# A change to a kernel

A Trainium2 kernel in raw Bass. Each change is traced through the code before it is run; then its result is given, and at the end why.

## The inputs

From the reference program:

~~~python
D_MODEL = 2048
BATCH = 1
SEQ = 256
DEPTH = 2
GRID_W = 64
HEAD_DIM = 128
A_HEADS = 8
A_KV_HEADS = 2
B_HEADS = 4
B_Q_LORA = 512
B_KV_LORA = 256
B_NOPE = 128
B_ROPE = 64
B_V = 128
C_HEADS = 4
WIN_ROWS = 8
WIN_COLS = 16
D_MIX = A_HEADS * HEAD_DIM + B_HEADS * B_V + C_HEADS * HEAD_DIM
Q_BLOCK = 128
ROPE_THETA = 10000.0
NORM_EPS = 1e-6
IN_SPLITS = (
    A_HEADS * HEAD_DIM,
    A_KV_HEADS * HEAD_DIM,
    A_KV_HEADS * HEAD_DIM,
    A_HEADS * HEAD_DIM,
    B_Q_LORA,
    B_KV_LORA,
    B_ROPE,
    B_HEADS * B_V,
    C_HEADS * HEAD_DIM,
    C_HEADS * HEAD_DIM,
    C_HEADS * HEAD_DIM,
    C_HEADS * HEAD_DIM,
)
D_IN = sum(IN_SPLITS)
DEPTH_2 = 1
MIX_WIDTH = D_MODEL
NSA_HEAD_DIM = 64
NSA_HEADS = (MIX_WIDTH // 2) // NSA_HEAD_DIM
NSA_KV_HEADS = max(1, NSA_HEADS // 4)
NSA_GROUP = NSA_HEADS // NSA_KV_HEADS
NSA_WIDTH = NSA_HEADS * NSA_HEAD_DIM
NSA_KV_WIDTH = NSA_KV_HEADS * NSA_HEAD_DIM
CMP_LEN = 32
CMP_STRIDE = 16
CMP_HIDDEN = 128
EPS = 1e-6
def setup_inputs(seed=0):
    out = dict(first_inputs(seed))
    for name, value in second_inputs(seed + 1).items():
        if name != "x":
            out[name + "_2"] = value
    return out
def setup_inputs(seed=0):
    import zlib
    import numpy as np
    out = dict(_drawn_inputs(seed))
    spreads = {}
    factors = {'b_q_norm': 2.673,
     'b_ada_2': 7.85,
     'g_norm_mix_2': 8.0,
     'g_norm_ffn_2': 26.553,
     'g_norm_final_2': 8.058,
     'cmp_pe_k_2': 8.0,
     'cmp_pe_v_2': 43.693,
     'cmp_k_w1_2': 3.299,
     'cmp_k_w2_2': 3.147,
     'g_nsa_out_2': 64.0,
     'g_ret_out_2': 8.0,
     'peer_u_2': 2.669}
    for name, (base, spread) in spreads.items():
        noise = np.random.default_rng([zlib.crc32(name.encode()), seed]).standard_normal(out[name].shape)
        drawn = base * np.exp(spread * noise) if base else spread * noise
        out[name] = __import__('jax').numpy.asarray(drawn.astype(out[name].dtype))
    for name, factor in factors.items():
        out[name] = (out[name] * factor).astype(out[name].dtype)
    return out
~~~

## The kernel

This version passes the check below. Parts that the changes do not touch are left out, as marked.

~~~python
from contextlib import ExitStack
import numpy as np
import concourse.bass as bass
from concourse import mybir
P = 128
F32 = mybir.dt.float32
F32R = mybir.dt.float32r
F16 = mybir.dt.float16
U32 = mybir.dt.uint32
ALU = mybir.AluOpType
ACT = mybir.ActivationFunctionType
AX = mybir.AxisListType.X
SEQ, DM = 256, 2048
T = SEQ // P
KD = DM // P
LAYERS = 2
HD = 128
GRID = 64
EPS = 1e-6
MASKED = -1e30
NSA_HEADS, NSA_D = 16, 64
CMP_LEN, CMP_STRIDE = 32, 16
NCMP = (SEQ - CMP_LEN) // CMP_STRIDE + 1
RET_HEADS = 8
PEER_HEADS, KEYS, TOPK = 8, 128, 16
PAIRS = PEER_HEADS * TOPK
MODS = 6
R = 4
UNIT = 2048
TM_G, FM_G, LAT_G, WO_G = 6, 6, 1, 4
LAYER_G = TM_G + FM_G + LAT_G + WO_G
TM2_G, FM2_G, CMP_G, WQ_G = 3, 10, 1, 4
G_TM2 = LAYERS * LAYER_G
G_FM2 = G_TM2 + TM2_G
G_CMP = G_FM2 + 4
G_WO2 = G_FM2 + FM2_G + CMP_G
G_WQ = G_WO2 + WO_G
G_EXP = G_WQ + WQ_G
PARTS = 4
PART = KEYS // PARTS
PART_G = PART // R
EXPERT_ORDER = ("U0", "U1", "V0", "U2", "V1", "U3", "V2", "V3")
G_OF = {name: G_EXP + i * PART_G for i, name in enumerate(EXPERT_ORDER)}
HALVED = "V2"
BANK_ORDER = ((0, 0), (0, 1), (1, 0), (0, 2), (0, 3), (1, 1), (1, 2), (1, 3))
PASS_G = PART_G // 2
GROUPS = G_EXP + len(EXPERT_ORDER) * PART_G
BATCH = 8
assert SEQ // BATCH == PART
ADA_UNIT = DM // 2
ADA_UNITS = MODS * KD * 2
ADA_TM, ADA_FM, ADA_ATT, ADA_WO = 22, 18, 2, 16
ADA_LAYER = ADA_TM + ADA_FM + ADA_ATT + ADA_WO
ADA_TM2, ADA_FM2, ADA_NSA, ADA_WO2 = 16, 38, 2, 20
A_TM2 = LAYERS * ADA_LAYER
A_FM2 = A_TM2 + ADA_TM2
A_NSA = A_FM2 + ADA_FM2
A_WO2 = A_NSA + ADA_NSA
assert A_WO2 + ADA_WO2 == ADA_UNITS
MOD_ORDER = (0, 1, 2, 5, 3, 4)
SHIFT_MIX, SCALE_MIX, GATE_MIX, GATE_FFN, SHIFT_FFN, SCALE_FFN = range(MODS)
MOD_CUTS = (0, KD * 2, A_WO2 // 2, ADA_UNITS // 2)
A_Q, A_K, A_V, B_CQ, C_V, B_CKV, B_KR, TM_W = 0, 1024, 1280, 1536, 2048, 2560, 2816, 3072
QK_HEADS = 10
ROUNDS = 8
PLACE = (3, 2, 0, 1)
# ... lines 67 to 73 stand in the diff
V_S, V_W, V_R, TM2_W = 0, 256, 512, 1536
NQ, KC, VC, KS, KW, RQ, RK, RG, FM2_C = 0, 8, 10, 12, 14, 16, 24, 32, 40
NGATE = 3 * NSA_HEADS
CMP_CHUNK = (G_CMP - G_FM2) * R
def fm2_unit(chunk):
    late = chunk - CMP_CHUNK
    if late < 2:
        return G_FM2 + chunk // R, chunk % R
    if late < 4:
        return G_CMP + 1, late - 2
    return G_FM2 + chunk // R + 1, chunk % R
SMALL = {}
_at = 0
for _name, _n in (("ident", P), ("one", 1), ("pow", 32), ("g_pre", 4 * KD), ("b_qn", 2 * 4), ("b_kvn", 2 * 2),
                  ("b_ada", MODS * KD), ("iota", P)):
    SMALL[_name] = (_at, _n)
    _at += _n
SMALL_W = _at
CONST1 = {}
_at = 0
for _name, _n in (("cos", T * 128), ("sin", T * 128), ("cos_b", T * 64), ("sin_b", T * 64),
                  ("g_qk", LAYERS * 2 * 128), ("nbr", SEQ)):
    CONST1[_name] = (_at, _n)
    _at += _n
CONST1_W = _at
CONST2 = {}
_at = 0
for _name, _n in (("dist", 3 * P), ("g_nsa", 8), ("g_ret", 8), ("cmp_bias", NSA_HEADS * T * NCMP), ("w_gate", KD * NGATE),
                  ("row_ok", T), ("w2k", P), ("w2v", NSA_D), ("pe", 2 * CMP_LEN), ("own", 8)):
    CONST2[_name] = (_at, _n)
    _at += _n
CONST2_W = _at
DECAY_W = RET_HEADS * 3 * P
SLOPES = np.exp2(-8.0 * (np.arange(NSA_HEADS, dtype=np.float32) + 1.0) / NSA_HEADS).astype(np.float32)
def nsa_chunk(h):
    g, r = h // 4, h % 4
    return (g // 2) * 4 + r, g % 2
def blocks(unit, cols):
    if cols == 512:
        return unit
    return unit.rearrange("p (k c) -> p k c", c=512)[:, :, 0:cols]
FM_SLOTS = FM_G * R
FM_MODS = [()] * 11 + [(0,), (1, 2), (3,), (4, 5), (6,), (7, 8), (9,), (10, 11), (12,), (13, 14), (15,), (16,), (17,)]
assert len(FM_MODS) == FM_SLOTS and sum(map(len, FM_MODS)) == ADA_FM
class Steps:
    def __init__(self, eng, sem):
        self.eng, self.sem, self.base, self.n = eng, sem, 0, 0
    def region(self, base):
        self.base, self.n = base, 0
    def __call__(self, ins):
        ins.then_inc(self.sem, 1)
        self.n += 1
    def done(self):
        self.eng.wait_ge(self.sem, self.base + self.n)
HH = 4672
WH = HH + 2 * KD * SEQ
WL = WH + 2 * UNIT
ACTS = WL + 2 * UNIT
# ... lines 132 to 134 left out
def block(nc, stream, ada, cond, small, const1, const2, decays, keys, nbr_bias, g_post, g_final, x, out):
# ... lines 136 to 140 left out
    with ctx:
# ... lines 142 to 169 left out
        ps = ctx.enter_context(nc.psum_tensor("ps", [P, 8, 512], F32))
# ... lines 171 to 264 left out
        gw = area(144, T, NGATE, buf=stat)
# ... lines 266 to 278 left out
        unit_done = sem("unit_done")
# ... lines 280 to 289 left out
        tm_free, fm_free = sem("tm_free"), sem("fm_free")
# ... lines 291 to 300 left out
        t_full, pt_done, pv_full, o_done = sem("t_full"), sem("pt_done"), sem("pv_full"), sem("o_done")
        s_masked = sem("s_masked")
# ... lines 303 to 321 left out
        hi_done, lo_done = sem("hi_done"), sem("lo_done")
# ... lines 323 to 334 left out
        TM_N = TM_G + WO_G
        N_TM2 = LAYERS * TM_N
# ... lines 337 to 343 left out
        def _(sp):
# ... lines 345 to 348 left out
                cols = slice(half * (DM // 2), (half + 1) * (DM // 2))
                sp.dma_start(X[:, 1, cols], x[0, P:2 * P, cols]).then_inc(x_load[1 + half], 16)
            sp.dma_start(crow, cond.rearrange("p (a b) -> p a b", a=2)).then_inc(cond_ready, 16)
            for s in range(1, R):
                sp.dma_start(ring[:, s, :], stream[s]).then_inc(w_ready[s], 16)
            def refill(g):
                for s in range(R):
                    sp.wait_ge(lo_done, g * R + (s + 1 - R))
                    sp.dma_start(ring[:, s, :], stream[g * R + s]).then_inc(w_ready[s], 16)
            with sp.Fori(1, G_CMP + 1) as g:
                refill(g)
            for g in (G_CMP + 1, G_CMP + 2):
                for s in range(R):
                    if s < 2:
                        sp.wait_ge(lo_done, g * R + (s + 1 - R))
                    else:
                        sp.wait_ge(unit_done, g * R + (s + 1 - R))
                    sp.dma_start(ring[:, s, :], stream[g * R + s]).then_inc(w_ready[s], 16)
            with sp.Fori(G_CMP + 3, G_WO2) as g:
                refill(g)
            for s in range(R):
                if s < 2:
                    sp.wait_ge(n_t, s + 1)
                else:
                    sp.wait_ge(lo_done, G_WO2 * R + (s + 1 - R))
                sp.dma_start(ring[:, s, :], stream[G_WO2 * R + s]).then_inc(w_ready[s], 16)
            with sp.Fori(G_WO2 + 1, GROUPS) as g:
                refill(g)
            sp.wait_ge(unit_done, G_OF["V3"] * R)
            sp.dma_start(gfin, g_final).then_inc(gfin_ready, 16)
            for j in range(4):
                t, half = j // 2, j % 2
                cols = slice(half * (DM // 2), (half + 1) * (DM // 2))
                sp.wait_ge(fin_ready, j + 1)
                sp.dma_start(out[0, t * P:(t + 1) * P, cols], X[:, t, cols]).then_inc(out_done, 16)
            sp.wait_ge(out_done, 16 * 4)
        @blk.tensor
        def _(pe):
            mm = pe.matmul
            def unit(g, s):
                pe.wait_ge(w_ready[s], 16 * (g + 1))
            def settle():
                pe.sem_inc(pe_passed, 1)
            def keep_awake(n, bank):
                for _ in range(n):
                    mm(ps[:, bank, 0:P], ident, ident, start=True, stop=True)
            def split(g, c):
                pe.wait_ge(lo_done, g * R + (c + 1))
            def operand_part(use, part):
                pe.wait_ge(hl_done, use * 4 + (part + 1))
                settle()
            def norm_part(l, part):
                pe.wait_ge(nl_done, l * 8 + 2 * (part + 1))
                settle()
            def rows_slice(g, s, pair, cols, place, first, end):
                for n in range(first, end):
                    t, kk, j = n // 12, n // 3 % 4, n % 3
                    tok, w, k = slice(t * P, (t + 1) * P), slice(kk * 512, kk * 512 + cols), 4 * place[s] + kk
                    lhs, rhs = ((hh, wh), (hh, wl), (hl, wh))[j]
# ... lines 408 to 414 stand in the diff
                    if s == 1:
                        for norm, part in rest:
                            transposed(norm, part)
                    if between is not None and s:
                        between(s)
                    if s or not begun:
                        if use is not None:
                            operand_part(use, s)
# ... lines 423 to 429 stand in the diff
                pe.wait_ge(fm_free, n + free)
                if halves is None:
                    pe.wait_ge(hi_done, g * R + (c + 1))
                else:
                    pe.wait_ge(hi_half, halves)
                for k in range(KD):
                    if halves is not None and k == KD // 2:
                        pe.wait_ge(hi_done, g * R + (c + 1))
                    if use is not None and k % 4 == 0:
                        operand_part(use, k // 4)
                    mm(ps[:, 4 + c, :], wh[:, c % 2, k * P:(k + 1) * P], hhl[:, k, :, :].rearrange("p a b -> p (a b)"),
                       start=(k == 0), stop=False, skip_group_check=True)
                if halves is None:
                    split(g, c)
                else:
                    pe.wait_ge(lo_half, halves)
                for k in range(KD):
                    if halves is not None and k == KD // 2:
                        split(g, c)
                        settle()
                    last = mm(ps[:, 4 + c, 0:SEQ], wl[:, c % 2, k * P:(k + 1) * P], hh[:, k, :], start=False,
                              stop=(k == KD - 1), skip_group_check=True)
                last.then_inc(unit_done, 1)
            def prenorm(i, banks):
                for b in range(8):
                    if b % 2 == 0:
                        pe.wait_ge(xn_done, i * 8 + (b + 2))
                    for kk in range(2):
                        k = 2 * b + kk
                        for t in range(T):
                            last = pe.transpose(ps[:, banks[b], kk * SEQ + t * P:kk * SEQ + (t + 1) * P],
                                                Xn[:, t, k * P:(k + 1) * P], ident)
                    last.then_inc(ht_full, 1)
            def transposed(i, part, banks=T_BANKS):
                pe.wait_ge(xn_done, i * 8 + 2 * (part + 1))
                for b in (2 * part, 2 * part + 1):
                    for kk in range(2):
                        k = 2 * b + kk
                        for t in range(T):
                            last = pe.transpose(ps[:, banks[b], kk * SEQ + t * P:kk * SEQ + (t + 1) * P],
                                                Xn[:, t, k * P:(k + 1) * P], ident)
                    last.then_inc(ht_full, 1)
            pe.wait_ge(small_ready, 16)
            with pe.Fori(0, LAYERS) as l:
                for part in range(3):
                    transposed(l, part)
                for i in range(TM_G - 2):
                    rows_group(l * LAYER_G + i, l * TM_N + i, i % 2, layer=None if i else l, rest=() if i else ((l, 3),))
                for p, cols in ((0, 512), (1, TM_END)):
                    rows_group(l * LAYER_G + (TM_G - 2 + p), l * TM_N + (TM_G - 2 + p), p, cols)
                with pe.Fori(0, FM_G) as i:
                    for c in range(R):
                        up(l * LAYER_G + i + TM_G, c, l * FM_C + i * R + c)
                pe.wait_ge(qk_ready, 2 * (l + 1))
                for b in range(5):
                    if b == 4:
                        pe.wait_ge(fm_free, (l + 1) * FM_C + R)
                    for half in range(2):
                        for t in range(T):
# ... lines 489 to 500 left out
                def scores(j):
                    i, pair = j // 2, 2 * (j % 2)
                    for hh2 in range(2):
                        h = pair + hh2
                        for t in range(T):
                            o = ps[:, pair + hh2, t * SEQ:(t + 1) * SEQ]
                            q = slice(t * P, (t + 1) * P)
                            if i < 2:
                                last = mm(o, qkT[:, 4 * i + h, q], qkT[:, 8 + i, :], start=True, stop=True)
                            elif i == 2:
                                mm(o, qn_heads[:, h // 2, h % 2, q], knT[:, h, :], start=True, stop=False)
                                last = mm(o, qp_heads[0:64, h // 2, h % 2, q], kpT[0:64, :], start=False, stop=True)
                            else:
                                last = mm(o, PF[:, C_Q + h, q], PF[:, C_K + h, :], start=True, stop=True)
                    last.then_inc(s_full, 1)
                pe.wait_ge(tr_done, 5 * (l + 1))
                scores(0)
                scores(1)
                gl = l * LAYER_G + TM_G + FM_G
                pe.wait_ge(lt_done, 6 * (l + 1))
                settle()
                unit(gl, 0)
                for c in range(4):
                    for k in range(4):
                        last = mm(ps[:, 4 + c // 2, (c % 2) * SEQ:(c % 2 + 1) * SEQ],
                                  ring[:, 0, k * 512 + c * P:k * 512 + (c + 1) * P], cqT[:, k, :],
                                  start=(k == 0), stop=(k == 3))
                last.then_inc(unit_done, 1)
                unit(gl, 1)
                for t in range(T):
                    for k in range(4):
                        last = mm(ps[:, 6, t * 256:(t + 1) * 256], cqT[:, k, t * P:(t + 1) * P],
                                  ring[:, 1, k * 256:(k + 1) * 256], start=(k == 0), stop=(k == 3))
                last.then_inc(unit_done, 1)
                for t in range(T):
                    last = pe.transpose(ps[0:64, 7, t * P:(t + 1) * P], krot[:, 0, t, :], ident)
                last.then_inc(kpe_full, 1)
                pe.wait_ge(lat_done, 3 * l + 1)
                settle()
                unit(gl, 2)
                for c in range(4):
                    for k in range(2):
                        last = mm(ps[:, 4 + c // 2, (c % 2) * SEQ:(c % 2 + 1) * SEQ],
                                  ring[:, 2, k * 1024 + c * P:k * 1024 + (c + 1) * P], ckvT[:, k, :],
                                  start=(k == 0), stop=(k == 1))
                last.then_inc(unit_done, 1)
                pe.wait_ge(qpe_ready, l + 1)
                pe.wait_ge(kpe_done, l + 1)
                settle()
                unit(gl, 3)
                for t in range(T):
                    for k in range(2):
                        last = mm(ps[:, 6 + t, :], ckvT[:, k, t * P:(t + 1) * P],
                                  ring[:, 2, k * 1024 + 512:(k + 1) * 1024], start=(k == 0), stop=(k == 1))
                last.then_inc(unit_done, 1)
                pe.wait_ge(lat_done, 3 * l + 2)
                settle()
                pe.wait_ge(exp_done, ROUNDS * l + 2)
                settle()
                for h in range(4):
                    for t in range(T):
                        last = pe.transpose(ps[0:64, 2 + h // 2, (h % 2) * SEQ + t * P:(h % 2) * SEQ + (t + 1) * P],
                                            qpe[:, t, h, :], ident)
                last.then_inc(qpt_full, 1)
# ... lines 565 to 570 stand in the diff
                            for t in range(T):
# ... lines 572 to 584 stand in the diff
                            pe.wait_ge(qpt_done, l + 1)
                            settle()
                        scores(j + 2)
                    pe.wait_ge(pt_done, ROUNDS * l + (j + 1))
                    if j == 0:
                        pe.wait_ge(lat_done, 3 * l + 3)
                        settle()
                    if j >= 2:
                        pe.wait_ge(o_done, ROUNDS * l + (j - 1))
                    for hh2 in range(2):
                        h = pair + hh2
                        for kt in range(T):
                            v = (PT[:, kt, A_V + i * HD:A_V + (i + 1) * HD] if i < 2 else
                                 vB[:, kt, h * HD:(h + 1) * HD] if i == 2 else
                                 PT[:, kt, C_V + h * HD:C_V + (h + 1) * HD])
                            last = mm(ps[:, 6 + buf, hh2 * SEQ:(hh2 + 1) * SEQ], v, probT[buf][:, hh2, kt, :],
# ... lines 601 to 607 stand in the diff
                settle()
                for k in range(4 * part, 4 * part + 4):
                    for t in range(T):
                        last = mm(ps[:, 3 + 4 * t, 0:NGATE], hT[:, k, t * P:(t + 1) * P],
                                  c2("w_gate", KD, NGATE)[:, k, :], start=(k == 0), stop=(k == KD - 1))
                if part == 3:
                    last.then_inc(gates_full, 1)
            def between_first(s):
                if s < 3:
                    transposed(LAYERS, s + 1, TM2_BANKS)
                gates(s)
            transposed(LAYERS, 0, TM2_BANKS)
            transposed(LAYERS, 1, TM2_BANKS)
            pe.wait_ge(c2_ready, 16)
            gates(0)
            for i in range(TM2_G):
                if i == 1:
                    pe.wait_ge(gw_done, 1)
                rows_group(G_TM2 + i, N_TM2 + i, i % 2, use=None if i else LAYERS, between=None if i else between_first)
            def compress(w):
                pe.wait_ge(cin_done, w + 1)
                for u in range(2):
                    unit(G_CMP + w, 2 + u)
                    for j in range(16):
                        last = mm(ps[:, w, 0:4 * NCMP], ring[:, 2 + u, j * P:(j + 1) * P],
                                  cmp_in[w][:, :, 16 * u + j, :], start=(u == 0 and j == 0), stop=(u == 1 and j == 15))
                    last.then_inc(unit_done, 1)
            def compressed_keys():
                pe.wait_ge(hid_done, 1)
                mm(ps[:, 2, 0:4 * NCMP], c2("w2k"), hid[:, 0:4 * NCMP], start=True, stop=True).then_inc(kc_full, 1)
            def compressed_values():
                pe.wait_ge(hid_done, 2)
                for q in range(4):
                    last = mm(ps[0:8 * NCMP, 3, q * NSA_D:(q + 1) * NSA_D], hid_heads[:, q].rearrange("p a b -> p (a b)"),
                              c2("w2v"), start=True, stop=True)
                last.then_inc(kc_full, 1)
            def compressed_scores():
                pe.wait_ge(kc_done, 2)
                for t in range(T):
                    for c in range(8):
                        at = (t * 8 + c) * 2 * NCMP
                        last = mm(ps[:, 0, at:at + 2 * NCMP], PF2[:, NQ + c, t * P:(t + 1) * P],
                                  kcz.rearrange("p (f g) n -> p g f n", g=2)[:, c // 4, :, 0:NCMP], start=True, stop=True)
                last.then_inc(cs_full, 1)
            def compressed_transposes():
                pe.wait_ge(ce_done, 1)
                for j in range(2 * T):
                    last = pe.transpose(ps[0:8 * NCMP, 1, j * P:(j + 1) * P],
                                        cprob[:, 8 * j:8 * j + 8, :].rearrange("p a b -> p (a b)"), ident)
                last.then_inc(ct_full, 1)
            def compressed_outputs():
                pe.wait_ge(ct_done, 1)
                pe.wait_ge(vown_done, 1)
                for j in range(2 * T):
                    last = mm(ps[:, j, :], cprobT[0:8 * NCMP, j, :],
                              vown[0:8 * NCMP, j % 2].rearrange("p a b -> p (a b)"), start=True, stop=True)
                last.then_inc(cpv_full, 1)
            def up2(chunk, free=1):
# ... lines 666 to 712 left out
            for i in range(8):
# ... lines 714 to 724 left out
                elif i == 6:
# ... lines 726 to 786 left out
            for i in range(WO_G):
                rows_group(G_WO2 + i, N_WO2 + i, i % 2, use=None if i else LAYERS + 1, after_first=None if i else retained_rows)
# ... lines 789 to 794 left out
            pe.wait_ge(tm_free, N_WO2 + WO_G + 1)
# ... lines 796 to 805 left out
            def up_quarter(q):
# ... lines 807 to 811 left out
                elif q > 1:
# ... lines 813 to 825 left out
            def down(g, c, first, last_unit, halved=False, free=None):
                split(g, c)
# ... lines 828 to 839 left out
                last.then_inc(unit_done, 1)
# ... lines 841 to 855 left out
            def down_last(g):
                split(g, R - 1)
                b = (R - 1) % 2
                for n, (t, d) in enumerate(BANK_ORDER):
# ... lines 860 to 863 left out
                    last.then_inc(y_ready if n < 7 else unit_done, 1)
            def down_ends(g):
# ... lines 866 to 872 left out
                split(g, R - 2)
                for d in range(4):
                    bank(R - 2, 0, d)
                split(g, R - 1)
# ... lines 877 to 881 left out
            def down_half_last(g, c, p):
                split(g, c)
                for t in range(T):
# ... lines 885 to 891 left out
                    last.then_inc(unit_done if t else half_ready, 1)
            def down_half_unit(g, c, p, first, free=None):
                split(g, c)
# ... lines 895 to 904 left out
                last.then_inc(unit_done, 1)
# ... lines 906 to 929 left out
            for j in range(WQ_G * R):
                up(G_WQ + j // R, j % R, N_WQ + j, use=None if j else LAYERS + 2)
# ... lines 932 to 962 left out
        def _(act):
# ... lines 964 to 972 left out
            def prenorm(i, use, scale, shift, banks, weights=None):
                for part in range(4):
# ... lines 975 to 983 left out
                    act.wait_ge(ht_act, KD * (use - LAYERS) // 4 + 2 * (part + 1))
                    act.wait_ge(ht_dve, KD * (use - LAYERS) // 4 + 2 * (part + 1))
# ... lines 986 to 991 left out
            def high(g, c, free=False, cols=512, after=None):
                act.wait_ge(w_ready[c], 16 * (g + 1))
                if not free:
                    act.wait_ge(unit_done, g * R + (c - 1) if after is None else after)
                return f(blocks(wh[:, c % 2, :], cols), blocks(ring[:, c, :], cols), ACT.Copy)
            def next_high_halves(g, c):
                g, c = g + (c + 1) // R, (c + 1) % R
                act.wait_ge(unit_done, g * R + (c - 1))
# ... lines 1000 to 1006 left out
            def rows_slots(dst, g, col, pair, free=False, cols=512, after=512):
                for c in range(R):
                    next_high(g, c, free and c == 0, cols if c < R - 1 else after)
                rows_out(dst, g, col, pair, cols)
            def rows_out(dst, g, col, pair, cols=512):
                act.wait_ge(unit_done, g * R + R)
                f(dst[:, :, bass.ds(col, cols)], ps[:, 2 * pair:2 * pair + 2, 0:cols], ACT.Copy).then_inc(tm_free, 1)
            def half_out(dst, g, c, chunk):
                act.wait_ge(unit_done, g * R + (c + 1))
# ... lines 1016 to 1022 left out
            for l in range(LAYERS):
# ... lines 1024 to 1040 left out
                for i in range(1, TM_G - 2):
                    rows_slots(PT, l * LAYER_G + i, i * 512, i % 2)
                g = l * LAYER_G + (TM_G - 2)
                rows_slots(PT, g, (TM_G - 2) * 512, 0, after=TM_END)
                rows_slots(PT, g + 1, (TM_G - 1) * 512, 1, cols=TM_END)
                for j in range(FM_C - 1):
                    next_high(l * LAYER_G + (TM_G + j // R), j % R)
                    if j:
                        half_out(PF, l * LAYER_G + (TM_G + (j - 1) // R), (j - 1) % R, j - 1)
                    if 2 <= j < GATE_CHUNKS + 2:
                        shape(PF, l * FM_C + (j - 2), j - 2, ACT.Silu)
                for j in (FM_C - 2, FM_C - 1):
                    half_out(PF, l * LAYER_G + (TM_G + j // R), j % R, j)
# ... lines 1054 to 1056 left out
                def exps(j):
                    i, buf = j // 2, j % 2
                    act.wait_ge(nb_done, ROUNDS * l + (j + 1))
# ... lines 1060 to 1067 left out
                def transposed_out(j):
                    act.wait_ge(t_full, ROUNDS * l + (j + 1))
# ... lines 1070 to 1072 left out
                gl = l * LAYER_G + TM_G + FM_G
                act.wait_ge(unit_done, gl * R + 1)
                f(qnT, ps[:, 4:6, :], ACT.Copy).then_inc(lat_done, 1)
                act.wait_ge(unit_done, gl * R + 3)
                f(knT, ps[:, 4:6, :], ACT.Copy).then_inc(lat_done, 1)
                act.wait_ge(unit_done, gl * R + 4)
                f(vB, ps[:, 6:8, :], ACT.Copy).then_inc(lat_done, 1)
                act.sem_inc(hi_done, R)
                gw0 = l * LAYER_G + (TM_G + FM_G + LAT_G)
                def high_heads(part):
                    at = 4 * PLACE[part]
                    f(hh[:, at:at + 4, :], OT[:, 4 * part:4 * part + 4, :], ACT.Copy).then_inc(hh_done, 1)
                for j in range(ROUNDS):
                    if j == 2:
                        high(gw0, 0).then_inc(hi_done, 1)
                    if j < ROUNDS - 2:
                        if j < ROUNDS - 3:
                            transposed_out(j)
                        if j == ROUNDS - 4:
                            transposed_out(j + 1)
                        if j == 2:
                            act.wait_ge(o_done, ROUNDS * l + 2)
                            act.sem_inc(act_passed, 1)
                            high_heads(0)
                        elif j == 3:
                            next_high(gw0, 0)
                        exps(j + 2)
                act.wait_ge(o_done, ROUNDS * l + 4)
                act.sem_inc(act_passed, 1)
                high_heads(1)
                act.wait_ge(t_full, ROUNDS * (l + 1))
                f(probT[1], ps[:, 4:6, :], ACT.Copy).then_inc(pt_done, 1)
                act.wait_ge(o_done, ROUNDS * l + 6)
                high_heads(2)
                act.wait_ge(o_done, ROUNDS * (l + 1))
                high_heads(3)
                for i in range(WO_G):
                    g = l * LAYER_G + (TM_G + FM_G + LAT_G + i)
                    for c in range(R):
                        if i or c:
                            next_high(g, c)
                        if i and c == 0:
                            act.wait_ge(tm_free, l * TM_N + (TM_G + i + 2))
# ... lines 1116 to 1120 left out
                        elif i and c == 2:
# ... lines 1122 to 1128 left out
                act.wait_ge(unit_done, g * R + R)
                for t in range(T):
                    if t:
                        act.wait_ge(yg_done, 5 * l + 4)
                    f(lsquares[:, t, 0:512], ps[:, 2 + t, :], ACT.Square,
                      accum_out=ypart[:, t, WO_G - 1:WO_G]).then_inc(tm_free if t else ylast_sq, 1)
# ... lines 1135 to 1143 left out
            f(gw, ps[:, 3:8:4, 0:NGATE], ACT.Sigmoid).then_inc(gw_done, 1)
# ... lines 1145 to 1160 left out
            for j in range(FM2_C):
# ... lines 1162 to 1165 left out
                if j == CMP_CHUNK + 2:
                    act.wait_ge(unit_done, G_CMP * R + R)
                    f(hid[:, 0:4 * NCMP], ps[:, 0, 0:4 * NCMP], ACT.Gelu_apprx_tanh).then_inc(hid_done, 1)
                elif j == CMP_CHUNK + 4:
                    act.wait_ge(unit_done, (G_CMP + 1) * R + R)
                    f(hid_heads, ps[:, 1, 0:4 * NCMP].rearrange("p (q n) -> p q n", q=4).unsqueeze(2).to_broadcast([P, 4, 8, NCMP]),
                      ACT.Gelu_apprx_tanh).then_inc(hid_done, 1)
                elif j == CMP_CHUNK + 6:
# ... lines 1174 to 1180 left out
                elif j == FM2_C - 2:
                    nexps(1, 0)
                elif j == FM2_C - 1:
# ... lines 1184 to 1192 left out
            for i in range(8):
# ... lines 1194 to 1201 left out
                elif i == 6:
# ... lines 1203 to 1289 left out
            def up_quarter(q):
# ... lines 1291 to 1334 left out
                elif q == PARTS - 1:
# ... lines 1336 to 1355 left out
            def down_quarter(q):
# ... lines 1357 to 1366 left out
                if q == PARTS - 1:
                    act.wait_ge(w_ready[R - 1], 16 * (g + 1))
                    f(last_h, ring[:, R - 1, :], ACT.Copy).then_inc(last_high, 1)
                    act.wait_ge(unit_done, g * R + (R - 2))
# ... lines 1371 to 1395 left out
        def _(pool):
# ... lines 1397 to 1438 left out
            for l in range(LAYERS):
# ... lines 1440 to 1446 left out
                pool.wait_ge(unit_done, l * (LAYER_G * R) + (TM_G + FM_G) * R)
# ... lines 1448 to 1454 left out
                pool.wait_ge(o_done, ROUNDS * (l + 1))
# ... lines 1456 to 1467 left out
                pool.wait_ge(tm_free, l * TM_N + (TM_N + 2))
# ... lines 1469 to 1497 left out
            pool.wait_ge(unit_done, G_FM2 * R + 1)
# ... lines 1499 to 1504 left out
            pool.wait_ge(unit_done, G_WO2 * R)
# ... lines 1506 to 1552 left out
        def _(dve):
# ... lines 1554 to 1571 left out
            def prenorm(i, use, scale, shift, banks, weights=None):
# ... lines 1573 to 1588 left out
                for part in range(4):
                    if part < 3 and not (weights is not None and part == 1):
                        shifted(part + 1)
                    low_part(parts[part], use, part)
# ... lines 1593 to 1599 left out
                dve.wait_ge(hl_done, use * 4 + 4)
# ... lines 1601 to 1603 left out
            def low_part(src, use, part, at=None):
                at = part if at is None else at
                k = slice(4 * at, 4 * at + 4)
                dve.wait_ge(hh_done, use * 4 + (part + 1))
                tt(hl[:, k, :], src, hh[:, k, :].bitcast(F32), ALU.subtract).then_inc(hl_done, 1)
            def low_operand(parts, use):
                for part in range(4):
                    low_part(parts[part], use, part)
                dve.wait_ge(hl_done, use * 4 + 4)
# ... lines 1613 to 1628 left out
            def take_modulation(part):
                first, end = MOD_CUTS[part], MOD_CUTS[part + 1]
                cols = slice(first, end)
                pair = mod_parts[:, 2 * first:2 * end].rearrange("p (a b) -> p a b", b=2)
                dve.wait_ge(a_used, 2 * end + 2)
                tt(mod[:, cols], pair[:, :, 0], pair[:, :, 1], ALU.add).then_inc(mod_sum, 1)
                dve.wait_ge(mod_sum, part + 1)
                tt(mod[:, cols], mod[:, cols], small_of("b_ada")[:, cols], ALU.add).then_inc(mod_done, 1)
            def swapped(src, tmp, sin, heads, half):
                def split(a):
                    return a.rearrange("p h (a s n) -> p h a s n", a=2, s=2)
                s5 = sin.rearrange("p (a s n) -> p a s n", a=2, s=2)
                for s in range(2):
                    st(tt(split(tmp)[:, :, :, s, :], split(src)[:, :, :, 1 - s, :],
# ... lines 1643 to 1653 left out
            dve.sem_inc(tm_free, 2)
# ... lines 1655 to 1666 left out
            for l in range(LAYERS):
# ... lines 1668 to 1675 left out
                for b in range(8):
# ... lines 1677 to 1688 left out
                    elif b == 5:
# ... lines 1690 to 1695 left out
                for j in range((TM_G - 2) * R):
# ... lines 1697 to 1699 left out
                for j in range(2 * R):
                    next_low(l * LAYER_G + (TM_G - 2 + j // R), j % R, TM_END if R - 1 <= j < 2 * R - 1 else 512)
                    if j < R + 2:
                        modulation(l_ada + (TM_G // 2 - 1) * R, j)
# ... lines 1704 to 1741 left out
                for j in range(FM_G * R):
                    if j < FM_G * R - 1:
                        next_low(l * LAYER_G + (TM_G + j // R), j % R)
                    if j:
                        column_sum(PF, l * FM_C + (j - 1), (j - 1) % R, j - 1)
                    if j == 1:
                        dve.wait_ge(tm_free, l * TM_N + (TM_G + 2))
                        head_squares(0)
                    elif j == 2:
                        sums_of(0)
                    elif j == 3:
                        head_squares(1)
                    elif j == 4:
                        sums_of(1)
                        dve.sem_inc(qss_done, 1)
                    elif j == 5:
# ... lines 1758 to 1760 left out
                    elif j == 6:
                        gains()
                        swap(0)
                    elif j == 7:
                        turn(0)
                    elif j == 8:
                        scaled(1)
                        gains()
                    elif j == 9:
                        swap(1)
                        latents()
                    elif j == 10:
# ... lines 1773 to 1784 left out
                def maxima(j):
                    i, buf = j // 2, j % 2
                    dve.wait_ge(s_full, ROUNDS * l + (j + 1))
                    pair = ps[:, 2 * buf:2 * buf + 2, :]
                    src = pair.rearrange("p h (t k) -> p (h t) k", t=T)
                    scale = {0: HD ** -0.5, 1: HD ** -0.5, 2: (HD + 64) ** -0.5, 3: 1.0}[i]
                    if i == 3:
                        dve.wait_ge(bias_masked, l + 1)
                        dve.wait_ge(t_full, ROUNDS * l + (j - 1))
                        stt(prob[buf].rearrange("p h t k -> p (h t k)"), pair.rearrange("p h k -> p (h k)"), HD ** -0.5,
                            nbias[:, 2 * buf:2 * buf + 2].rearrange("p h t k -> p (h t k)"), ALU.mult, ALU.add).then_inc(s_masked, 1)
                        dve.wait_ge(s_masked, 2 * l + (j - ROUNDS + 3))
                        src = prob[buf].rearrange("p h t k -> p (h t) k")
                    st(v.tensor_reduce(mx[:, buf, 0:4], src, AX, ALU.max))
                    st.done()
                    ts(nb[:, buf, 0:4], mx[:, buf, 0:4], -scale, None, ALU.mult).then_inc(nb_done, 1)
                def low_heads(part):
                    low_part(OT[:, 4 * part:4 * part + 4, :], l, part, PLACE[part])
                def normalise(j):
                    buf = j % 2
                    dve.wait_ge(exp_done, ROUNDS * l + (j + 1))
                    st(v.reciprocal(rinv[:, buf, 0:4], rs[:, buf, 0:4]))
                    st.done()
                    p4 = prob[buf].rearrange("p h t k -> p (h t) k")
                    tt(p4, p4, rinv[:, buf, 0:4].unsqueeze(2).to_broadcast([P, 4, SEQ]), ALU.mult).then_inc(p_ready, 1)
                l_att = l_ada + (ADA_TM + ADA_FM) // 2
                maxima(0)
                maxima(1)
                modulation(l_att, 0)
                modulation(l_att, 1)
                gl = l * LAYER_G + TM_G + FM_G
                dve.wait_ge(unit_done, gl * R + 2)
                for t in range(T):
                    ins = rotate(qpe[:, t], ps[:, 6, t * 256:(t + 1) * 256].rearrange("p (h n) -> p h n", h=4), qpe2[:, t],
                                 c1("cos_b", T, 64)[:, t, :], c1("sin_b", T, 64)[:, t, :], 4, 16)
                    if t < T - 1:
                        st(ins)
                    else:
                        st.done()
                        ins.then_inc(qpe_ready, 1)
                dve.wait_ge(kpe_full, l + 1)
                v.tensor_copy(kpT[0:64, :], ps[0:64, 7, 0:SEQ]).then_inc(kpe_done, 1)
                normalise(0)
                dve.wait_ge(qpt_full, l + 1)
                v.tensor_copy(qpT[0:64], ps[0:64, 2:4, :]).then_inc(qpt_done, 1)
                dve.wait_ge(unit_done, gl * R + R)
                dve.sem_inc(lo_done, R)
                dve.wait_ge(shaped, (l + 1) * GATE_CHUNKS)
                g0 = l * LAYER_G + (TM_G + FM_G + LAT_G)
                for j in range(ROUNDS):
                    if j == ROUNDS - 2:
                        dve.wait_ge(t_full, ROUNDS * l + (j + 1))
                        v.tensor_copy(probT[j % 2].rearrange("p h t k -> p (h t k)"),
                                      ps[:, 4:6, :].rearrange("p a b -> p (a b)")).then_inc(pt_done, 1)
                    if j < ROUNDS - 1:
                        normalise(j + 1)
                    if j == 2:
                        low(g0, 0).then_inc(lo_done, 1)
                    elif j == 3:
                        low_heads(0)
                    elif j == ROUNDS - 2:
# ... lines 1846 to 1858 stand in the diff
                def columns(group):
                    return slice(group * 512, (group + 1) * 512)
                def shares(t, group):
                    w = columns(group)
                    stt(xscratch[:, t, :], X[:, t, w], 1.0, Y[:, t, w], ALU.mult, ALU.mult,
                        accum_out=xgpart[:, t, group:group + 1]).then_inc(xg_sum, 1)
                for j in range(WO_G * R):
                    if j:
                        next_low(g0 + j // R, j % R)
                    modulation(l_att + ADA_ATT // 2, j)
                    i, c = j // R, j % R
                    if j == 1:
                        if l + 1 < LAYERS:
                            take_gains(l + 1)
                        else:
                            take_modulation(0)
                            dve.wait_ge(mod_done, 1)
                            scales(0, 1)
                    if i and c == 1:
                        if i == 1:
                            dve.wait_ge(gpost_ready, 16 * l + 16)
                        dve.wait_ge(ysq_done, 2 * (3 * l + i))
                        w = columns(i - 1)
                        tt(Y[:, :, w], Y[:, :, w], gpost[:, w].unsqueeze(1).to_broadcast([P, T, 512]), ALU.mult).then_inc(yg_done, 1)
                    elif i and c == 2:
                        dve.wait_ge(yg_done, 5 * l + i)
                        for t in range(T):
                            shares(t, i - 1)
                w = columns(WO_G - 1)
                dve.wait_ge(unit_done, (g0 + WO_G) * R)
                tt(Y[:, 1, w], ps[:, 3, :], gpost[:, w], ALU.mult).then_inc(yg_done, 1)
                dve.wait_ge(ylast_sq, l + 1)
                tt(Y[:, 0, w], ps[:, 2, :], gpost[:, w], ALU.mult).then_inc(yg_done, 1)
                for t in (1, 0):
                    dve.wait_ge(yg_done, 5 * l + (4 if t else 5))
                    shares(t, WO_G - 1)
                dve.wait_ge(yrs_done, l + 1)
                dve.sem_inc(dve_passed, 1)
                x_block(l, 0)
                x_block(l, 1)
            prenorm(LAYERS, LAYERS, lambda k: gsc[:, 0, k:k + 1], lambda k: mod[:, k:k + 1], TM2_BANKS, weights=G_TM2)
            for c in range(R):
                if c > 1:
                    next_low(G_TM2, c)
                modulation(A_TM2 // 2, c)
            with dve.Fori(1, TM2_G) as i:
                for c, tiles in enumerate(((0,), (1, 2), (3,), (4, 5))):
                    next_low(i + G_TM2, c)
                    for j in tiles:
                        modulation(i * 3 + (A_TM2 // 2 - 1), j)
            values = [PT2[:, t, V_R:V_R + RET_HEADS * HD].rearrange("p (h d) -> p h d", d=HD) for t in range(T)]
            means = crs[:, 0:RET_HEADS]
            pe_cols = c2("pe", 2, CMP_LEN)
            def value_means(t):
                st(v.tensor_reduce(means, values[t], AX, ALU.add))
                st.done()
                st(ts(means, means, 1.0 / HD, None, ALU.mult))
            def centre(t):
                st.done()
# ... lines 1918 to 1926 left out
            gwv = gw.rearrange("p t (h b) -> p t h b", b=3)
# ... lines 1928 to 2022 left out
            for j in range(FM2_C):
# ... lines 2024 to 2029 left out
                if 2 <= j < 6:
                    if j == 2:
                        dve.wait_ge(tm_free, N_WO2 + 2)
# ... lines 2033 to 2073 left out
            for i in range(8):
# ... lines 2075 to 2086 left out
                elif i == 6:
# ... lines 2088 to 2111 left out
            for j in range(WO_G * R):
# ... lines 2113 to 2118 left out
                if i and c == 1:
                    w = slice((i - 1) * 512, i * 512)
                    dve.wait_ge(tm_free, N_WO2 + i + 2)
# ... lines 2122 to 2126 left out
            dve.wait_ge(unit_done, (G_WO2 + WO_G) * R)
# ... lines 2128 to 2293 left out
            def take_sum(q):
                y = ysum[q % 2]
                for p in range(R):
                    if p < R - 1:
                        dve.wait_ge(y_ready, 7 * q + (3, 6, 7)[p])
                    else:
                        dve.wait_ge(unit_done, G_OF[f"U{q + 2}"] * R)
# ... lines 2301 to 2320 left out
            def take_half(p):
                dve.wait_ge(unit_done, (G_OF[HALVED] + (p + 1) * PASS_G) * R)
# ... lines 2323 to 2334 left out
            def down_halves(q):
                for p in range(2):
# ... lines 2337 to 2346 left out
                    for c in range(R):
# ... lines 2348 to 2353 left out
                        elif p == 0:
# ... lines 2355 to 2469 left out
def weight_stream(a):
    empty = np.zeros((1, P, UNIT), np.float32)
    units = []
    for l in range(LAYERS):
        w = a["w_in"][l]
        (aq, ak, av, ag, cq, ckv, kr, bg, q3, k3, v3, g3) = np.split(
# ... lines 2476 to 2488 left out
    (q, kc, vc, ks, vs, kw, vw, ga, qr, kr, vr, gr) = np.split(
# ... lines 2490 to 2598 left out
~~~

## The check

Each version is built for the chip and then run in the instruction-level simulator with its race detector on. The run must end, and the outputs must be finite and agree with the reference within bounds. A version can fail by a data race, a semaphore race, a deadlock, NaN or inf, wrong values, a read of memory that it has not written, or a refusal by the build. The simulator fills memory that was never written with NaN and refuses most reads of bytes that still belong to an earlier tile. The race detector takes semaphore waits and drains, with what follows from them, as order. Queue order serves between TensorE's matmuls and transposes, except in the row-tile case below; on another engine it does not order a compute instruction's write after an earlier compute instruction's read, whatever the distance. It also counts as data races, when nothing orders them, two engines on one PSUM bank and 32-partition quadrant, reads included; two matmuls from different row tiles of one tiling mode into one bank and quadrant; and two Pool instructions in which different Q7 cores both read or both write the same 16 partitions, the cores being counted from each operand's start partition. A wait on an engine's compute instruction covers its earlier compute instructions. Most reads of SBUF or PSUM bytes last written under another tensor's name are refused, padding included.

## Change 1, to the kernel above

~~~diff
--- before.py
+++ after.py
@@ -67,7 +67,7 @@
 T_BANKS = (4, 5, 6, 7, 2, 3, 4, 5)
 TM2_BANKS = (4, 5, 6, 2, 4, 5, 6, 2)
 WQ_BANKS = (4, 5, 6, 7, 0, 1, 2, 3)
-EARLY = (8, 13)
+EARLY = (5, 19, 24)
 TM_END = B_KR + 64 - (TM_G - 1) * 512
 GATE_CHUNKS = 16
 C_Q, C_K, FM_C = 16, 20, 24
@@ -408,7 +408,7 @@
                     last = mm(ps[:, 2 * pair + t, 0:cols], lhs[:, k, tok], rhs[:, s % 2, w], start=s == 0 and kk == 0 and j == 0,
                               stop=s == R - 1 and kk == 3 and j == 2, skip_group_check=True)
                 return last
-            def rows_group(g, n, pair, cols=512, use=None, layer=None, after_first=None, place=(0, 1, 2, 3), begun=0, rest=(), between=None):
+            def rows_group(g, n, pair, cols=512, use=None, layer=None, after_first=None, place=(0, 1, 2, 3), begun=False, rest=(), between=None):
                 if not begun:
                     pe.wait_ge(tm_free, n + 1)
                 for s in range(R):
@@ -423,7 +423,7 @@
                         if layer is not None:
                             norm_part(layer, s)
                         split(g, s)
-                    rows_slice(g, s, pair, cols, place, 0 if s else begun, 24).then_inc(unit_done, 1)
+                        rows_slice(g, s, pair, cols, place, 0, 24).then_inc(unit_done, 1)
                     if after_first is not None and s == 0:
                         after_first()
             def up(g, c, n, use=None, halves=None, free=1):
@@ -565,6 +565,12 @@
                 gw = l * LAYER_G + (TM_G + FM_G + LAT_G)
                 for j in range(ROUNDS):
                     i, pair, buf = j // 2, 2 * (j % 2), j % 2
+                    if j == ROUNDS - 2:
+                        pe.wait_ge(tm_free, l * TM_N + (TM_G + 1))
+                        pe.wait_ge(s_masked, 2 * l + 1)
+                        operand_part(l, 0)
+                        split(gw, 0)
+                        rows_slice(gw, 0, 0, 512, PLACE, 0, EARLY[0])
                     pe.wait_ge(p_ready, ROUNDS * l + (j + 1))
                     for hh2 in range(2):
                         for kt in range(T):
@@ -572,13 +578,10 @@
                                 last = pe.transpose(ps[:, 4 + hh2, kt * SEQ + t * P:kt * SEQ + (t + 1) * P],
                                                     prob[buf][:, hh2, t, kt * P:(kt + 1) * P], ident)
                     last.then_inc(t_full, 1)
-                    if j == ROUNDS - 2:
-                        pe.wait_ge(tm_free, l * TM_N + (TM_G + 1))
-                        operand_part(l, 0)
-                        split(gw, 0)
-                        rows_slice(gw, 0, 0, 512, PLACE, 0, EARLY[0])
-                    elif j == ROUNDS - 1:
-                        rows_slice(gw, 0, 0, 512, PLACE, EARLY[0], EARLY[1])
+                    if j >= ROUNDS - 2:
+                        last = rows_slice(gw, 0, 0, 512, PLACE, EARLY[j - (ROUNDS - 2)], EARLY[j - (ROUNDS - 2) + 1])
+                        if j == ROUNDS - 1:
+                            last.then_inc(unit_done, 1)
                     if j < ROUNDS - 2:
                         pe.wait_ge(exp_done, ROUNDS * l + (j + 1))
                         if j == 1:
@@ -601,7 +604,7 @@
                                       start=(kt == 0), stop=(kt == 1))
                     last.then_inc(pv_full, 1)
                 for i in range(WO_G):
-                    rows_group(gw + i, l * TM_N + (TM_G + i), i % 2, use=None if i else l, place=PLACE, begun=0 if i else EARLY[1])
+                    rows_group(gw + i, l * TM_N + (TM_G + i), i % 2, use=None if i else l, place=PLACE, begun=i == 0)
                 keep_awake(40, 7)
             def gates(part):
                 pe.wait_ge(hh_done, LAYERS * 4 + (part + 1))
@@ -1846,13 +1849,14 @@
                         next_low(g0, 0)
                     if j < ROUNDS - 2:
                         maxima(j + 2)
+                    if j == ROUNDS - 1:
+                        low_heads(1)
                     dve.wait_ge(pv_full, ROUNDS * l + (j + 1))
                     heads = slice(2 * j, 2 * j + 2)
                     tt(OT[:, heads, :].rearrange("p h k -> p (h k)"), ps[:, 6 + j % 2, :],
                        PF[:, heads, :].rearrange("p h k -> p (h k)"), ALU.mult).then_inc(o_done, 1)
+                low_heads(2)
                 dve.wait_ge(o_done, ROUNDS * (l + 1))
-                low_heads(1)
-                low_heads(2)
                 low_heads(3)
                 dve.wait_ge(hl_done, l * 4 + 4)
                 dve.sem_inc(dve_passed, 1)
~~~

### Trace

1. Hunks, in order.
 - `EARLY` goes from `(8, 13)` to `(5, 19, 24)`.
 - `rows_group`: `begun` becomes a flag, and the `rows_slice(...).then_inc(unit_done, 1)` line moves inside `if s or not begun:` with range 0..24.
 - PE, j == 6: before the `p_ready` wait there are now waits on `tm_free`, `s_masked`, `hl_done` and `lo_done`, then matmuls 0..4 of unit `gw,0` into bank 0.
 - PE, after the transposes: j=6 runs 5..18 and j=7 runs 19..23, the last one incrementing `unit_done`.
 - The WO caller passes `begun=i == 0`.
 - DVE: `low_heads(1)` moves into j == 7 before the `pv_full` wait, and `low_heads(2)` moves before the `o_done` wait. They write `hl` and read `OT` and `hh`.

2. Are all 24 matmuls issued once, with one increment? The slices are range(0,5), range(5,19) and range(19,24), so 24 in all. For i=0, s=0 the condition `if s or not begun` is false, so nothing repeats. The increment is `last.then_inc(unit_done, 1)` at j=7, where `last` is the return value of `rows_slice`, n=23. For s=1..3 the slice runs with `operand_part(l, s)` and `split(gw, s)`. For i=1..3, `begun` is False and s=0 runs whole. `unit_done` reaches gw*R+1 as before. Other printed callers use the default False, so the indentation changes nothing for them.

3. Start flags. `start=s == 0 and kk == 0 and j == 0` is true at n=0 (t=0, bank 0) and n=12 (t=1, bank 1). Matmuls 0..4 lie in bank 0, 5..11 finish that bank's share, and 12..23 lie in bank 1. Between the slices PE writes only banks 4, 5 (transposes) and 6, 7 (pv). The Trainium skill states that a first-flag matmul clears written bits over its own 2 KiB bank only, so bank 0's partial sum survives the transposes.

4. Is bank 0 free when the five matmuls start before `p_ready`? Banks 0, 1 hold `scores(6)`, since pair = 2*(6%2) = 0. That was issued at j=4 after `exp_done` 8l+5, so `exps(4)` has finished reading. The reader of `scores(6)` is `maxima(6)`: i == 3, and its `stt` reads `pair` and increments `s_masked`. The later reduce uses `src = prob[buf]...`, not PSUM. Layer 0: `s_masked` reaches 1 at j=6 and 2 at j=7. Layer 1: 3 and 4. The DVE waits use 2l+(j-5), so 2l+1 and 2l+2. The new PE wait `2 * l + 1` is therefore exactly the end of `maxima(6)`'s PSUM read.

5. Could ACT's `exps(6)` still read bank 0? Its body is left out. The printed lines place the scaled and biased scores only in `prob[buf]`, with scale 1.0 for i == 3, so an exponential of the biased scores has its source in `prob`. Nothing printed contradicts this. `maxima(7)` may run at the same time, but it reads banks 2 and 3.

6. Can two different increments meet the `s_masked` wait? All come from DVE, and `maxima(6)` waits for its own before `maxima(7)` can issue. The waited value has one source.

7. Operands of the early matmuls. `operand_part(l, 0)` waits `hl_done` 4l+1, from `low_heads(0)` in DVE j=3, after `hh_done` 4l+1 from `high_heads(0)`. `split(gw, 0)` waits `lo_done` gw*R+1, from `low(g0, 0)` in DVE j=2, following `sem_inc(lo_done, R)` for the latent group. `tm_free` at l*TM_N+7 is satisfied by the initial 2 plus five `rows_out`. `wh` and `wl` slot 0 are next due for unit 2, whose high copy waits `unit_done` gw*R+1 (the pattern `unit_done, g*R + (c - 1)`), given only after n=23. The body of `next_low` is left out, but that count still means that all slot 0 reads are over.

8. Does the earlier wait at PE j=6 form a cycle? DVE j=6 first waits `t_full` 8l+7, which PE gives after the new waits. PE needs DVE j=2 (`low`), j=3 (`low_heads(0)`) and j=4 (`maxima(6)`). Those need `scores(6)` from PE j=4, `t_full` 8l+5 from PE j=4, and ACT's `high_heads(0)`, which needs `o_done` 8l+2. All precede PE j=6. `p_ready` 8l+7 comes from `normalise(6)` at DVE j=5. No cycle.

9. `low_heads(1)` at DVE j=7 waits `hh_done` 4l+2. ACT gives it in `high_heads(1)`, after `exps(7)` (which needs `nb_done` 8l+8, DVE j=5) and `o_done` 8l+4 (DVE j=3). It comes before ACT's wait `t_full, ROUNDS * (l + 1)`. PE j=7 transposes need `p_ready` 8l+8 from `normalise(7)`, DVE j=6, already passed. ACT then copies `probT[1]`, PE issues pv(7), and DVE's `pv_full` wait closes. No loop here.

10. Does `low_heads(1)` overwrite `hl` that PE is reading? It writes k = 4*PLACE[1] = 8..11. The running slices use place[0]=3, so k = 12..15. The FM matmuls that read the whole `hhl` ended before DVE's wait `unit_done, gl * R + R`. Disjoint from one, ordered after the other.

11. DVE's read of its own writes: `OT[:, 4:8]` was written at j=2 and 3. The Trainium skill warns that the Vector engine's automatic per-op DRAIN does not make a same-engine read-after-write safe, so a wait or an explicit drain is needed. The chain is `o_done` 8l+4, waited on by ACT, then `hh_done` 4l+2, waited on by DVE. For part 2, `OT[:, 8:12]` comes from j=4, 5, through `o_done` 8l+6 and `hh_done` 4l+3. Part 3 still follows `o_done` 8(l+1). The removed position after that wait took no needed order with it, and `hl_done` still rises in part order 0, 1, 2, 3.

12. `unit_done` gw*R+1 now fires before pv(7), so it no longer covers those reads of `probT[1]` and `PT`. The shown accesses that follow pv(7) go by `pv_full`, `o_done` or `unit_done` gw*R+R. The last needs `hl_done` 4l+4, itself after `o_done` 8(l+1). ACT's next writes to `wh` are unrelated to pv's operands.

13. Shapes and legality: the matmuls are the same instructions on the same tensors, only cut at other n. `2 * l + 1` is an ordinary expression in the loop variable, like the other waits. No new memory appears.

14. Weighing: no fault found. The riskiest new access is matmul n=0 writing bank 0 before `p_ready`; `pe.wait_ge(s_masked, 2 * l + 1)` closes it, with the unseen `exps` body as the remaining doubt. The moved low parts are closed by `dve.wait_ge(hh_done, use * 4 + (part + 1))`. The forecast is a pass.

Verdict before the run: it passes the check (chance of passing: 90 in 100).

### Result

The version passed the check. It also gave the right result on a Trainium2 chip.

## Why change 1 passed

A near version failed with a data race:

~~~text
PsumBankConflict: PSUM bank conflict (core 0): PE WRITE(ps) and the earlier DVE READ(ps) both use PSUM bank 0, partitions 0-31, and nothing orders them: the earlier instruction is DVE instruction #224 and engine PE is only synchronized with DVE instructions through #223.
[cut]
~~~

From that version to this one:

~~~diff
--- before.py
+++ after.py
@@ -568,4 +568,5 @@
                     if j == ROUNDS - 2:
                         pe.wait_ge(tm_free, l * TM_N + (TM_G + 1))
+                        pe.wait_ge(s_masked, 2 * l + 1)
                         operand_part(l, 0)
                         split(gw, 0)
~~~

The riskiest spot is the first WO matmuls, moved ahead of `pe.wait_ge(p_ready, ROUNDS * l + (j + 1))` at j = 6. They write bank 0, where `scores(6)` put its result, and DVE's `maxima(6)` reads that bank with its `stt` on `pair`.

In the passing kernel the slice stood after the `p_ready` wait for 8l+7. `normalise(6)` gives that in DVE round 5, after `maxima(6)` in round 4, so the wait covered the read.

In the new place PE has only waited `p_ready` 8l+6, from `normalise(5)`, which DVE issues just before `maxima(6)`. `operand_part(l, 0)` and `split(gw, 0)` rest on rounds 3 and 2, earlier still. The near version lacks `pe.wait_ge(s_masked, 2 * l + 1)`, and its message says PE is ordered only through DVE #223 while #224 reads bank 0. Likely #223 is the `p_ready` multiply of `normalise(5)` and #224 the `stt`.

That `stt` itself increments `s_masked`, to 2l+1 for j = 6, and the later reduce takes `prob[buf]`, so the added wait ends the last DVE read of those scores. The deciding rule, in the check and the Trainium skill's PSUM page, is that two engines on one bank and quadrant need an order, reads included.

The trace in hindsight. The forecast was right. Step 4 decided it: it named `maxima(6)`'s `stt` as the reader of bank 0 and matched `2 * l + 1` to the increment on that instruction, which is the hazard the near version met. Its counts hold for both layers (1 and 2, then 3 and 4). 

Step 5 rested on the left-out body of `exps`, and step 7 partly on the left-out `next_low`; the pass settles both doubts for the simulator, and the chip run gave the right result separately. Step 8 did not list `bias_masked`, whose increments are not printed; the run ended, so no deadlock arises from it.

To carry over. When TensorE work is moved ahead of a wait, list which other engine's PSUM reads that wait covered and find the increment, in the new place, of the last instruction reading the reused bank.
